# A change to a kernel

A Trainium2 kernel in Tile. Each change is traced through the code before it is run; then its result is given, and at the end why.

## The inputs

From the reference program:

~~~python
D_MODEL = 1024
BATCH = 1
SEQ = 2048
DEPTH = 1
MIX_WIDTH = D_MODEL
CONV_WIDTH = MIX_WIDTH // 2
SGU_WIDTH = MIX_WIDTH - CONV_WIDTH
HEAD_DIM = 64
CONV_HEADS = CONV_WIDTH // HEAD_DIM
SGU_HEADS = SGU_WIDTH // HEAD_DIM
CONV_K = 3
CHUNK = 128
IN_COLS = 3 * CONV_WIDTH + 2 * SGU_WIDTH
D_FF = ((8 * D_MODEL // 3 + 255) // 256) * 256
N_MOD = 6
EPS = 1e-6
kernel_name = "hybrid_shortconv_chunked_sgu_adaln"
_first_inputs = setup_inputs
_narrow_inputs = setup_inputs
_drawn_inputs = setup_inputs
def setup_inputs(seed: int = 0) -> dict:
    key = jax.random.key(seed)
    ks = jax.random.split(key, 20)
    f32 = jnp.float32
    nrm = lambda k, shape, scale: jax.random.normal(k, shape, f32) * scale
    gain = lambda k, shape: 1.0 + 0.02 * jax.random.normal(k, shape, f32)
    return {
        "x": nrm(ks[0], (BATCH, SEQ, D_MODEL), 1.0),
        "c": nrm(ks[1], (BATCH, D_MODEL), 1.0),
        "w_mod": nrm(ks[2], (DEPTH, D_MODEL, N_MOD * D_MODEL), D_MODEL ** -0.5),
        "b_mod": nrm(ks[3], (DEPTH, N_MOD * D_MODEL), 0.01),
        "norm_mix": gain(ks[4], (DEPTH, D_MODEL)),
        "w_in": nrm(ks[5], (DEPTH, D_MODEL, IN_COLS), D_MODEL ** -0.5),
        "conv_w": nrm(ks[6], (DEPTH, CONV_K, CONV_WIDTH), CONV_K ** -0.5),
        "v_norm": gain(ks[7], (DEPTH, SGU_WIDTH)),
        "w_s": nrm(ks[8], (DEPTH, SGU_HEADS, CHUNK, CHUNK), CHUNK ** -0.5),
        "b_s": gain(ks[9], (DEPTH, SGU_HEADS, CHUNK)),
        "out_norm_a": gain(ks[10], (DEPTH, CONV_WIDTH)),
        "out_norm_b": gain(ks[11], (DEPTH, SGU_WIDTH)),
        "w_out": nrm(ks[12], (DEPTH, MIX_WIDTH, D_MODEL), MIX_WIDTH ** -0.5),
        "norm_ffn": gain(ks[13], (DEPTH, D_MODEL)),
        "w_up": nrm(ks[14], (DEPTH, D_MODEL, 2 * D_FF), D_MODEL ** -0.5),
        "w_down": nrm(ks[15], (DEPTH, D_FF, D_MODEL), D_FF ** -0.5),
        "norm_final": gain(ks[16], (D_MODEL,)),
    }
def setup_inputs(seed=0):
    import zlib
    import numpy as np
    out = dict(_first_inputs(seed))
    spreads = {}
    factors = {'b_mod': 3.433,
     'norm_mix': 3.884,
     'v_norm': 8.0,
     'b_s': 8.0,
     'out_norm_a': 7.032,
     'out_norm_b': 7.067,
     'norm_ffn': 4.388,
     'norm_final': 2.906}
    for name, (base, spread) in spreads.items():
        noise = np.random.default_rng([zlib.crc32(name.encode()), seed]).standard_normal(out[name].shape)
        drawn = base * np.exp(spread * noise) if base else spread * noise
        out[name] = __import__('jax').numpy.asarray(drawn.astype(out[name].dtype))
    for name, factor in factors.items():
        out[name] = (out[name] * factor).astype(out[name].dtype)
    return out
def setup_inputs(seed=0):
    out = dict(_narrow_inputs(seed))
    wider = {'v_norm': 6.12, 'b_s': 4.27, 'out_norm_a': 3.33, 'out_norm_b': 3.36, 'norm_final': 3.24}
    for name, times in wider.items():
        mean = out[name].mean()
        out[name] = (mean + times * (out[name] - mean)).astype(out[name].dtype)
    return out
def setup_inputs(seed=0):
    import zlib
    import numpy as np
    out = dict(_drawn_inputs(seed))
    spreads = {}
    factors = {}
    for name, (base, spread) in spreads.items():
        noise = np.random.default_rng([zlib.crc32(name.encode()), seed]).standard_normal(out[name].shape)
        drawn = base * np.exp(spread * noise) if base else spread * noise
        out[name] = __import__('jax').numpy.asarray(drawn.astype(out[name].dtype))
    for name, factor in factors.items():
        out[name] = (out[name] * factor).astype(out[name].dtype)
    return out
~~~

## The kernel

This version passes the check below.

~~~python
from contextlib import ExitStack, nullcontext
import concourse.bass as bass
import concourse.tile as tile
from concourse import mybir
from concourse.masks import make_identity
from concourse._compat import with_exitstack
F32 = mybir.dt.float32
F32R = mybir.dt.float32r
AF = mybir.ActivationFunctionType
ALU = mybir.AluOpType
P = 128
S = 2048
D = 1024
CW = 512
FF = 2816
HD = 64
NH = 8
Q = 512
NQ = S // Q
NB = 2
QB = NQ // NB
KT = D // P
CT = CW // P
NJ = FF // P
NPR = NJ // 2
EPS = 1e-6
HS = 0.375 ** 0.2
V_NMIX, V_NFFN, V_NFIN, V_ONA, V_ONB, V_CW, V_BMOD, V_BS = 0, 8, 16, 24, 28, 32, 44, 92
NVEC = 100
U_CONV, U_V, U_U, U_OUT, U_FF = 0, 12, 16, 20, 28
NU = U_FF + 3 * NJ
LEFT = {"P1": "A11", "P2": "A12", "P3": "S4", "P4": "A22", "P5": "S1", "P6": "S2", "P7": "S3"}
RIGHT = {"P1": "B11", "P2": "B21", "P3": "B22", "P4": "T4", "P5": "T1", "P6": "T2", "P7": "T3"}
RIGHTS = tuple(RIGHT.values())
@with_exitstack
def trunk_kernel(
    ctx: ExitStack,
    tc: tile.TileContext,
    xT: bass.AP,
    crow: bass.AP,
    wpair: bass.AP,
    wmodT: bass.AP,
    vecs: bass.AP,
    vnorm: bass.AP,
    wsT: bass.AP,
    wts: bass.AP,
    outT: bass.AP,
):
    nc = tc.nc
    const = ctx.enter_context(tc.tile_pool(name="const", bufs=1))
    pool = ctx.enter_context(tc.tile_pool(name="pool", bufs=1))
    psum = ctx.enter_context(tc.tile_pool(name="psum", bufs=8, space=bass.MemoryType.PSUM))
    gd = [{n: tc.dram_tile([P, NB, Q], F32, name=f"gd_{p}_{n}") for n in RIGHTS} for p in range(NPR)]
    sd = [tc.dram_tile([P, 4, 512], F32, name=f"sd_{p}") for p in range(NPR)]
    hd = [{n: tc.dram_tile([P, 4, Q], F32, name=f"hd_{b}_{n}") for n in RIGHTS} for b in range(NB)]
    xd = [[tc.dram_tile([P, 4, Q], F32, name=f"xd_{b}_{k}") for k in range(4)] for b in range(NB)]
    rd = [[tc.dram_tile([P, Q], F32, name=f"rd_{b}_{i}") for i in range(QB)] for b in range(NB)]
    def ps_tile(name):
        return psum.tile([P, Q], F32, tag="ps", name=name)
    def panel(name, shape, dt=F32R):
        return pool.tile(shape, dt, tag="panel", name=name, bufs=14)
    def xslot(name, shape, dt=F32):
        return pool.tile(shape, dt, tag="x", name=name, bufs=4)
    def wslot(name):
        return pool.tile([P, 2, 512], F32R, tag="w", name=name, bufs=6)
    def rawslot(name):
        return pool.tile([P, 1024], F32, tag="raw", name=name, bufs=4)
    def tmx(name):
        return pool.tile([P, Q + 2], F32, tag="t", name=name, bufs=17)
    def tmp(name):
        return tmx(name)[:, :Q]
    vec = const.tile([P, NVEC], F32, name="vec")
    ident = const.tile([P, P], F32, name="ident")
    ones_r = {n: const.tile([P, P], F32R, name=f"ones_{n}") for n in (D, CW)}
    for n, ones in ones_r.items():
        nc.vector.memset(ident, 1.0 / n)
        nc.vector.tensor_copy(ones, ident)
    ones_d = ones_r[D].bitcast(F32)
    eps_t = const.tile([P, 1], F32, name="eps_t")
    nc.vector.memset(eps_t, EPS * HS ** -2)
    make_identity(nc, ident)
    mod = const.tile([P, 48], F32, name="mod")
    gain = const.tile([P, 2, KT], F32, name="gain")
    halo = const.tile([P, CT, 2], F32, name="halo")
    nc.vector.memset(halo, 0.0)
    vn_b = const.tile([P, CW], F32, name="vn_b")
    def vcol(i):
        return vec[:, i:i + 1]
    def gcol(dt):
        return mod[:, 40 + dt:41 + dt]
    def rsqrt_into(r, ms, n):
        nc.scalar.activation(r, ms, AF.Abs_reciprocal_sqrt, bias=eps_t, scale=HS ** -2)
        y = tmp("y")[:, :n]
        a = tmp("a")[:, :n]
        nc.vector.tensor_mul(y, r, r)
        nc.vector.scalar_tensor_tensor(out=y, in0=ms, scalar=EPS, in1=y, op0=ALU.add, op1=ALU.mult)
        nc.vector.scalar_tensor_tensor(
            out=a, in0=y, scalar=-10.0 / 3.0 * HS ** 2, in1=y, op0=ALU.add, op1=ALU.mult
        )
        nc.vector.scalar_tensor_tensor(out=r, in0=a, scalar=5.0 * HS ** 4, in1=r, op0=ALU.add, op1=ALU.mult)
    def square_into(acc, src, first, add=None):
        if first:
            square = nc.scalar.activation(acc, src, AF.Square)
        else:
            sq = tmp("sq")[:, :src.shape[-1]]
            square = nc.scalar.activation(sq, src, AF.Square)
            (add or nc.vector).tensor_add(acc, acc, sq)
        return square.ins
    def rms_finish(ms, n, name):
        r = tmp(f"R_{name}")[:, :n]
        rsqrt_into(r, ms, n)
        return r
    def rms_sum(sums, name, add=None):
        total = sums[0]
        for t in sums[1:]:
            (add or nc.gpsimd).tensor_add(total, total, t)
        hi, lo = [pool.tile([P, Q + 2], F32R, tag="t", name=f"{k}_{name}", bufs=17)[:, :Q] for k in ("hi", "lo")]
        nc.scalar.copy(hi, total)
        nc.vector.tensor_sub(lo, total, hi.bitcast(F32))
        return hi, lo
    def rms_rows(halves, n, name):
        ms = ps_tile(f"ms_{name}")
        for k, h in enumerate(halves):
            nc.tensor.matmul(ms, ones_r[n], h, start=k == 0, stop=k == 1)
        return rms_finish(ms, Q, name)
    def split(dst, src, sub=None):
        nc.scalar.copy(dst[:, 0, :], src)
        (sub or nc.vector).tensor_sub(dst[:, 1, :], src, dst[:, 0, :].bitcast(F32))
    last = {}
    def load_raw(u, name):
        raw = rawslot(f"raw_{name}")
        last["load"] = nc.sync.dma_start(raw, wts[u]).ins
        return raw
    def halves(u, name, slot=None):
        raw = load_raw(u, name)
        out = []
        for k in range(2):
            w = (slot or wslot)(f"w_{name}_{k}")
            split(w, raw[:, k * 512:k * 512 + 512])
            out.append(w)
        return out
    def mm3(ps, l_hi, l_lo, r_hi, r_lo, start, stop, onto=False):
        nc.tensor.matmul(ps, l_hi, r_hi, start=start, stop=False, skip_group_check=onto)
        nc.tensor.matmul(ps, l_hi, r_lo, start=False, stop=False, skip_group_check=onto)
        nc.tensor.matmul(ps, l_lo, r_hi, start=False, stop=stop, skip_group_check=onto)
    def project(ps, ws, hq, kts=range(KT)):
        for kt in kts:
            w = ws[kt // 4]
            ksl = slice(kt % 4 * P, kt % 4 * P + P)
            mm3(ps, w[:, 0, ksl], w[:, 1, ksl], hq[kt][:, 0, :], hq[kt][:, 1, :], kt == 0, kt == KT - 1)
    cw = xslot("cw", [P, 2, D])
    cb = cw[:, 0, :]
    def add_bias(t):
        nc.vector.tensor_add(mod[:, t:t + 1], mod[:, t:t + 1], vcol(V_BMOD + t))
    def modulation(t, w):
        nc.vector.scalar_tensor_tensor(
            out=w, in0=w, scalar=1.0, in1=cb, op0=ALU.mult, op1=ALU.mult, accum_out=mod[:, t:t + 1]
        )
        add_bias(t)
    def gains(i, g0, kt):
        nc.vector.scalar_tensor_tensor(
            out=gain[:, i, kt:kt + 1], in0=mod[:, 24 * i + 8 + kt:24 * i + 9 + kt], scalar=1.0,
            in1=vcol(g0 + kt), op0=ALU.add, op1=ALU.mult,
        )
    todo = list(range(16, 48))
    def more_modulation(n):
        for _ in range(min(n, len(todo))):
            t = todo.pop(0)
            raw = rawslot(f"wm_{t}")
            nc.sync.dma_start(raw, wmodT[t - 16])
            modulation(t, raw)
            if 32 <= t < 40:
                gains(1, V_NFFN, t - 32)
    def scaled(dst, src, r, i, kt):
        nc.vector.scalar_tensor_tensor(
            out=dst, in0=src, scalar=gain[:, i, kt:kt + 1], in1=r, op0=ALU.mult, op1=ALU.mult
        )
    def shifted(h, u, i, kt):
        sh = mod[:, 24 * i + kt:24 * i + kt + 1]
        nc.scalar.activation(h[:, 0, :], u, AF.Identity, bias=sh)
        nc.vector.scalar_tensor_tensor(
            out=h[:, 1, :], in0=u, scalar=sh, in1=h[:, 0, :].bitcast(F32), op0=ALU.add, op1=ALU.subtract
        )
    def load_x(q):
        xs = []
        for kt in range(KT):
            xt = tmx(f"xin_{q}_{kt}")[:, :Q]
            nc.sync.dma_start(xt, xT[q, :, kt, :])
            xs.append(xt)
        return xs
    def x_squares(q, xs, add=None):
        acc = tmp(f"acc_sx_{q}")
        for kt in range(KT):
            square_into(acc, xs[kt], kt == 0, add)
        return acc
    def hi_lo_views(name, n):
        out = []
        for k in range(n // 2):
            t = panel(f"{name}_{k}", [P, 2, 2, Q])
            out += [t[:, 0], t[:, 1]]
        return out
    class Inputs:
        def __init__(self, q):
            self.q, self.h, self.t = q, [], None
        def add(self, src, r, kt, busy=False):
            if kt % 2 == 0:
                self.t = panel(f"h_{self.q}_{kt}", [P, 2, 2, Q])
            h = self.t[:, kt % 2]
            if busy:
                nc.gpsimd.tensor_mul(src, src, r)
                nc.scalar.activation(src, src, AF.Identity, bias=mod[:, kt:kt + 1], scale=gain[:, 0, kt:kt + 1])
                split(h, src)
            else:
                u = tmp(f"u_{self.q}_{kt}")
                scaled(u, src, r, 0, kt)
                shifted(h, u, 0, kt)
            self.h.append(h)
            return h
    class Conv:
        def __init__(self, b):
            self.b = b
            self.ya = None
            self.begun = set()
        def gate(self, ct, i, cg, hc, bg):
            b = self.b
            if self.ya is None:
                self.ya = [xslot(f"ya_{b}_{k}", [P, 4, Q]) for k in range(QB)]
                self.acc = [tmp(f"acc_sa_{b}_{k}") for k in range(QB)]
            cgs = tmp(f"cg_{b}_{ct}_{i}")
            nc.scalar.copy(cgs, cg)
            z = tmx(f"z_{b}_{ct}_{i}")
            nc.vector.tensor_copy(z[:, 0:2], halo[:, ct, :])
            nc.vector.tensor_mul(z[:, 2:], hc, cgs)
            nc.vector.tensor_copy(halo[:, ct, :], z[:, Q:Q + 2])
            t = tmp(f"cv_{b}_{ct}_{i}")
            nc.scalar.mul(t, z[:, 0:Q], vcol(V_CW + ct))
            for k in (1, 2):
                nc.vector.scalar_tensor_tensor(
                    out=t, in0=z[:, k:k + Q], scalar=vcol(V_CW + 4 * k + ct), in1=t,
                    op0=ALU.mult, op1=ALU.add,
                )
            y = self.ya[i][:, ct, :]
            nc.vector.tensor_mul(y, bg, t)
            square_into(self.acc[i], y, i not in self.begun)
            self.begun.add(i)
        def total(self):
            self.sums = [rms_sum([acc], f"a{self.b}_{i}") for i, acc in enumerate(self.acc)]
        def normalise(self, i):
            r = rms_rows(self.sums[i], CW, f"a{self.b}_{i}")
            for ct in range(CT):
                nc.vector.tensor_mul(self.ya[i][:, ct, :], self.ya[i][:, ct, :], r)
        def split(self, i):
            views = hi_lo_views(f"ya_{self.b}_{i}", CT)
            for ct in range(CT):
                scaled_split(views[ct], self.ya[i][:, ct, :], vcol(V_ONA + ct))
            return views
    def scaled_split(h, src, col):
        nc.scalar.mul(h[:, 0, :], src, col)
        nc.vector.scalar_tensor_tensor(
            out=h[:, 1, :], in0=src, scalar=col, in1=h[:, 0, :].bitcast(F32), op0=ALU.mult, op1=ALU.subtract
        )
    def token_rms(t, name):
        n = Q // P
        ms = pool.tile([P, n], F32, tag="ms", name=f"ms_{name}", bufs=1)
        for c in range(n):
            sq = tmp(f"sq_{name}")
            nc.scalar.activation(sq, t[:, c, :], AF.Square, accum_out=ms[:, c:c + 1])
        nc.vector.tensor_scalar_mul(ms, ms, 1.0 / CW)
        r = pool.tile([P, n], F32, tag="rt", name=f"rt_{name}", bufs=2)
        rsqrt_into(r, ms, n)
        return r
    def token_major(u0, hqs, outs, name, after=lambda kt: None):
        pss = [[ps_tile(f"{name}_{i}_{c}") for c in range(Q // P)] for i in range(len(hqs))]
        for kt in range(KT):
            if kt % 2 == 0:
                ws = halves(u0 + kt // 2, f"{name}_{kt // 2}")
            w = ws[kt % 2]
            for i, hq in enumerate(hqs):
                for c in range(Q // P):
                    csl = slice(c * P, c * P + P)
                    mm3(pss[i][c], hq[kt][:, 0, csl], hq[kt][:, 1, csl], w[:, 0, :], w[:, 1, :],
                        kt == 0, kt == KT - 1)
            after(kt)
        for i, out in enumerate(outs):
            for c in range(Q // P):
                nc.scalar.activation(out[:, c, :], pss[i][c], AF.Gelu_apprx_tanh)
    def spatial_gate(u, vn, ws_sb, name):
        for hp in range(NH // 2):
            ps = ps_tile(f"mx_{name}_{hp}").rearrange("p (h c d) -> p h c d", h=2, d=HD)
            for k in range(2):
                h = 2 * hp + k
                dsl = slice(h * HD, h * HD + HD)
                nc.tensor.matmul(ps[:, k], ws_sb[:, h * P:h * P + P], vn[:, :, dsl], start=True, stop=True)
            for k in range(2):
                h = 2 * hp + k
                dsl = slice(h * HD, h * HD + HD)
                nc.vector.scalar_tensor_tensor(
                    out=u[:, :, dsl], in0=ps[:, k], scalar=vcol(V_BS + h), in1=u[:, :, dsl],
                    op0=ALU.add, op1=ALU.mult,
                )
        r = token_rms(u, f"y_{name}")
        for c in range(Q // P):
            nc.vector.tensor_scalar_mul(u[:, c, :], u[:, c, :], r[:, c:c + 1])
    def channel_major(y, name):
        out = hi_lo_views(f"yb_{name}", CT)
        for ct in range(CT):
            ps = ps_tile(f"tr_{name}_{ct}")
            for c in range(Q // P):
                csl = slice(c * P, c * P + P)
                nc.tensor.transpose(ps[:, csl], y[:, c, ct * P:ct * P + P], ident)
            scaled_split(out[ct], ps, vcol(V_ONB + ct))
        return out
    def spatial_weights(dst):
        nc.sync.dma_start(dst.rearrange("p (h i) -> p h i", h=NH), wsT)
        nc.gpsimd.affine_select(
            out=dst.rearrange("p (h i) -> p h i", h=NH), in_=dst.rearrange("p (h i) -> p h i", h=NH),
            compare_op=ALU.is_ge, fill=0.0, base=0, pattern=[[0, NH], [1, P]], channel_multiplier=-1,
        )
    def mixer(b, hT, conv, ws_sb, step):
        vn = [panel(f"v_{b}_{i}", [P, 4, Q], F32) for i in range(QB)]
        conv.total()
        token_major(U_V, hT, vn, f"v{b}", lambda kt: (more_modulation(2), step()))
        for i in range(QB):
            conv.normalise(i)
        for i, v in enumerate(vn):
            r = token_rms(v, f"v{b}_{i}")
            for c in range(Q // P):
                nc.vector.scalar_tensor_tensor(
                    out=v[:, c, :], in0=v[:, c, :], scalar=r[:, c:c + 1], in1=vn_b, op0=ALU.mult, op1=ALU.mult
                )
        us = [panel(f"u_{b}_{i}", [P, 4, Q], F32) for i in range(QB)]
        y = []
        token_major(U_U, hT[:1], us[:1], f"u{b}_0", lambda kt: (more_modulation(1), step()))
        spatial_gate(us[0], vn[0], ws_sb, f"{b}_0")
        y.append(conv.split(0))
        def after(kt):
            step()
            if kt == 5:
                y[0] += channel_major(us[0], f"{b}_0")
        token_major(U_U, hT[1:], us[1:], f"u{b}_1", after)
        spatial_gate(us[1], vn[1], ws_sb, f"{b}_1")
        y.append(conv.split(1))
        return y, lambda: channel_major(us[1], f"{b}_1")
    def out_proj(b, y, late, step):
        xt = [xslot(f"x1_{b}_{k}", [P, 2, 2, Q]) for k in range(4)]
        for k in range(4):
            for d in range(2):
                nc.sync.dma_start(xt[k][:, d], xT[QB * b:QB * b + QB, :, 2 * k + d, :].rearrange("q p c -> p q c"))
        x1 = [xt[dt // 2][:, dt % 2] for dt in range(KT)]
        for i in range(QB):
            acc = tmp(f"s1_{b}_{i}")
            for dt in range(KT):
                ws = halves(U_OUT + dt, f"o{b}_{i}_{dt}")
                ps = ps_tile(f"o{b}_{i}_{dt}")
                project(ps, ws, y[i])
                x = x1[dt][:, i]
                nc.vector.scalar_tensor_tensor(
                    out=x, in0=ps, scalar=mod[:, 16 + dt:17 + dt], in1=x, op0=ALU.mult, op1=ALU.add
                )
                nc.sync.dma_start(xd[b][dt // 2][:, 2 * (dt % 2) + i, :], x)
                if dt < KT - 1:
                    square_into(acc, x, dt == 0)
                else:
                    sq = tmp("sq")
                    nc.scalar.activation(sq, x, AF.Square)
                if (i, dt) == (0, 1):
                    y[1] += late()
                step()
            late_rms.append((b, i, rms_sum([acc, sq], f"1{b}_{i}")))
    late_rms = []
    def finish_rms():
        for b, i, sums in late_rms:
            r = rms_rows(sums, D, f"1{b}_{i}")
            nc.sync.dma_start(rd[b][i], r)
        late_rms.clear()
    class Late:
        def __init__(self):
            self.stores = []
        def put(self, dst, t):
            self.stores.append((dst, t))
        def flush(self):
            with tc.issue_after(last["load"]):
                for dst, t in self.stores:
                    nc.sync.dma_start(dst, t)
            self.stores = []
    def ffn_inputs(b):
        late = Late()
        def put(name, kt, t):
            late.put(hd[b][name][:, kt, :], t)
        def get(i, kt):
            t = tmp(f"b_{b}_{i}_{kt}")
            nc.sync.dma_start(t, xd[b][kt // 2][:, 2 * (kt % 2) + i, :])
            return t
        def scale(i, t):
            nc.gpsimd.tensor_mul(t, t, rs[i])
        def shift(kt, t):
            nc.scalar.activation(
                t, t, AF.Identity, bias=mod[:, 24 + kt:25 + kt], scale=gain[:, 1, kt:kt + 1]
            )
        rs = [tmp(f"r_{b}_{i}") for i in range(QB)]
        for i in range(QB):
            nc.sync.dma_start(rs[i], rd[b][i])
        yield
        for kt in range(4):
            late.flush()
            b11, t1 = get(0, kt), get(1, kt)
            yield
            scale(0, b11)
            scale(1, t1)
            yield
            shift(kt, b11)
            shift(kt, t1)
            put("B11", kt, b11)
            t2 = get(1, kt + 4)
            yield
            late.flush()
            nc.gpsimd.tensor_sub(t1, t1, b11)
            put("T1", kt, t1)
            scale(1, t2)
            yield
            late.flush()
            shift(kt + 4, t2)
            put("B22", kt, t2)
            b21 = get(0, kt + 4)
            yield
            late.flush()
            scale(0, b21)
            yield
            shift(kt + 4, b21)
            put("B21", kt, b21)
            nc.gpsimd.tensor_sub(t2, t2, t1)
            put("T2", kt, t2)
            yield
            late.flush()
            nc.gpsimd.tensor_sub(b11, t2, b11)
            put("T3", kt, b11)
            yield
            late.flush()
            nc.gpsimd.tensor_sub(b21, b21, t2)
            put("T4", kt, b21)
            yield
        late.flush()
    def down_sums():
        late = Late()
        def get(p, name):
            t = tmp(f"{name}_d{p}")
            u = U_FF + 3 * (2 * p + int(name[2]) - 1) + 2
            nc.sync.dma_start(t, wts[u][:, 512 * (int(name[1]) - 1):][:, :512])
            return t
        def put(p, name, t):
            late.put(sd[p][:, ("S2", "S1", "S4", "S3").index(name), :], t)
        for p in range(NPR):
            a21, a22, a11 = [get(p, n) for n in ("A21", "A22", "A11")]
            nc.gpsimd.tensor_add(a21, a21, a22)
            put(p, "S1", a21)
            nc.gpsimd.tensor_sub(a11, a21, a11)
            put(p, "S2", a11)
            yield
            late.flush()
            nc.gpsimd.tensor_sub(a22, a22, a11)
            put(p, "S3", a22)
            a12 = get(p, "A12")
            nc.gpsimd.tensor_sub(a12, a12, a11)
            put(p, "S4", a12)
            yield
            late.flush()
    ORDER_UP = ("P1", "P5", "P6", "P2", "P7", "P3", "P4")
    BACKGROUND_0, BACKGROUND_1 = (1, 2, 4, 5), (2, 5)
    ORDER_DOWN = ("P1", "P6", "P7", "P4", "P5", "P3", "P2")
    class Panel:
        def __init__(self, b):
            self.b, self.t = b, {}
        def load(self, name):
            self.raw = []
            for kt in range(4):
                raw = tmp(f"raw_{name}_{self.b}_{kt}")
                nc.sync.dma_start(raw, hd[self.b][name][:, kt, :])
                self.raw.append(raw)
        def split(self, name):
            self.t[name] = hi_lo_views(f"{name}_{self.b}", 4)
            for kt in range(4):
                split(self.t[name][kt], self.raw[kt])
        def steps(self):
            for p in ORDER_UP:
                self.load(RIGHT[p])
                yield
                self.split(RIGHT[p])
                yield
    class Up:
        def __init__(self, b, j, t):
            self.b, self.j, self.t = b, j, t
            self.w, self.ps = {}, {}
            self.rg, self.ru = [load_raw(U_FF + 3 * j + k, f"gu{b}_{j}_{k}") for k in range(2)]
            self.sx = {}
        def put(self, name, src):
            if name[0] == "A":
                self.w[name] = wslot(f"{name}_{self.b}_{self.j}")
            else:
                k = "S1S2S3S4".index(name) // 4
                if k not in self.sx:
                    self.sx[k] = xslot(f"ws_{self.b}_{self.j}_{k}", [P, 2, 2, 512], F32R)
                self.w[name] = self.sx[k][:, int(name[1]) % 2]
            split(self.w[name], src)
        def weights(self, p):
            a11, a12, a21, a22 = self.rg[:, :512], self.rg[:, 512:], self.ru[:, :512], self.ru[:, 512:]
            if p == "P1":
                self.put("A11", a11)
                nc.gpsimd.tensor_add(a21, a21, a22)
                nc.gpsimd.tensor_sub(a11, a21, a11)
            elif p == "P5":
                self.put("S1", a21)
                nc.gpsimd.tensor_sub(a21, a22, a11)
            elif p == "P6":
                self.put("S2", a11)
            elif p == "P2":
                self.put("A12", a12)
                nc.gpsimd.tensor_sub(a12, a12, a11)
            elif p == "P7":
                self.put("S3", a21)
            elif p == "P3":
                self.put("S4", a12)
            else:
                self.put("A22", a22)
        def product(self, p):
            n = f"{self.b}_{self.j}"
            bank = {"P5": "d", "P3": "d", "P2": "e"}.get(p, "a")
            first = p in ("P1", "P5", "P2")
            if first:
                self.ps[bank] = ps_tile(f"gu{n}_{bank}")
            ps = self.ps[bank]
            w, t = self.w[LEFT[p]], self.t[RIGHT[p]]
            for kt in range(4):
                ksl = slice(kt * P, kt * P + P)
                mm3(ps, w[:, 0, ksl], w[:, 1, ksl], t[kt][:, 0, :], t[kt][:, 1, :],
                    first and kt == 0, kt == 3, not first)
            return getattr(self, "after_" + p)()
        def copy(self, name, bank):
            t = tmp(f"{name}_{self.b}_{self.j}")
            return t, nc.scalar.copy(t, self.ps[bank]).ins
        def after_P1(self):
            self.s, ins = self.copy("s", "a")
            return ins
        def after_P5(self):
            self.c22, ins = self.copy("c22", "d")
            return ins
        def after_P6(self):
            self.u, ins = self.copy("u", "a")
            return ins
        def after_P2(self):
            nc.vector.tensor_add(self.s, self.ps["e"], self.s)
            return nc.scalar.activation(self.s, self.s, AF.Silu).ins
        def after_P7(self):
            return nc.vector.tensor_add(self.c22, self.ps["a"], self.c22).ins
        def after_P3(self):
            nc.vector.tensor_add(self.u, self.ps["d"], self.u)
            nc.scalar.activation(self.u, self.u, AF.Silu)
            return nc.vector.tensor_mul(self.c22, self.c22, self.u).ins
        def after_P4(self):
            return nc.vector.tensor_mul(self.s, self.ps["a"], self.s).ins
    class Pair:
        def __init__(self, b, p, t):
            self.b, self.p = b, p
            self.us = [Up(b, 2 * p + k, t) for k in range(2)]
        def weights(self, prod):
            for u in self.us:
                u.weights(prod)
        def product(self, prod):
            for u in self.us:
                ins = u.product(prod)
            return ins
        def put(self, name, g):
            nc.sync.dma_start(gd[self.p][name][:, self.b, :], g)
        def sums(self):
            (b11, t1), (b21, b22) = [(u.s, u.c22) for u in self.us]
            nc.gpsimd.tensor_sub(t1, t1, b11)
            self.t2 = tmp(f"t2_{self.b}_{self.p}")
            nc.gpsimd.tensor_sub(self.t2, b22, t1)
        def stores(self):
            (b11, t1), (b21, b22) = [(u.s, u.c22) for u in self.us]
            for name, g in (("B11", b11), ("B21", b21), ("B22", b22), ("T1", t1), ("T2", self.t2)):
                self.put(name, g)
            nc.gpsimd.tensor_sub(b11, self.t2, b11)
            nc.gpsimd.tensor_sub(b21, b21, self.t2)
        def last_stores(self):
            self.put("T3", self.us[0].s)
            self.put("T4", self.us[1].s)
    def ups(panels, begin, backgrounds):
        todo = [(b, p) for b in range(NB) for p in range(NPR)]
        pair, before = begin, None
        for n, (b, p) in enumerate(todo):
            after = Pair(*todo[n + 1], panels[todo[n + 1][0]].t) if n + 1 < len(todo) else None
            bg = backgrounds[b]
            due = pair.due
            for k, prod in enumerate(ORDER_UP):
                ins = pair.product(prod)
                with tc.issue_after(ins):
                    if k == 0 and due:
                        pair.weights(due)
                    if k and after:
                        after.weights(ORDER_UP[k - 1])
                if p == NPR - 1 and b + 1 < NB:
                    if k:
                        panels[b + 1].split(RIGHT[ORDER_UP[k - 1]])
                    panels[b + 1].load(RIGHT[prod])
                elif p == 0 and b and k == 0:
                    panels[b].split(RIGHT[ORDER_UP[-1]])
                if before:
                    if k == 0:
                        before.sums()
                    if k == 3:
                        with tc.issue_after(last["load"]):
                            before.stores()
                    if k == 5:
                        with tc.issue_after(last["load"]):
                            before.last_stores()
                if k in (BACKGROUND_0, BACKGROUND_1)[b]:
                    next(bg, None)
            if after:
                after.due = ORDER_UP[-1]
            if p == NPR - 1:
                for _ in bg:
                    pass
            before, pair = pair, after
        return before
    def down(last_pair):
        x, ps = [[] for _ in range(NB)], {}
        fs = [Finish(b, x[b]) for b in range(NB)]
        def left(prod, p):
            w = wslot(f"{LEFT[prod]}_d{p}")
            name = LEFT[prod]
            if name[0] == "A":
                src = wts[U_FF + 3 * (2 * p + int(name[2]) - 1) + 2][:, 512 * (int(name[1]) - 1):][:, :512]
            else:
                src = sd[p][:, ("S2", "S1", "S4", "S3").index(name), :]
            raw = tmp(f"raw_{name}_d{p}")
            last["load"] = nc.sync.dma_start(raw, src).ins
            split(w, raw)
            return w
        def right(prod, p):
            t = panel(f"{RIGHT[prod]}_d{p}", [P, 2, NB * Q])
            raw = rawslot(f"raw_{RIGHT[prod]}_d{p}")
            nc.sync.dma_start(raw, gd[p][RIGHT[prod]].rearrange("p b q -> p (b q)"))
            split(t, raw)
            return [t[:, :, b * Q:b * Q + Q] for b in range(NB)]
        def products(prod, p, b, w, t, first, ss=range(4)):
            for s in ss:
                ssl = slice(s * P, s * P + P)
                mm3(ps[b, s], w[:, 0, ssl], w[:, 1, ssl], t[:, 0, :], t[:, 1, :],
                    first and p == 0, p == NPR - 1, not first)
        def update(b, s, hi, i):
            dt = s + 4 * hi
            nc.vector.scalar_tensor_tensor(
                out=x[b][dt][:, i], in0=ps[b, s], scalar=gcol(dt), in1=x[b][dt][:, i], op0=ALU.mult, op1=ALU.add
            )
        lands = {"P1": (0, 0), "P6": (0, 1), "P7": (1, 1), "P4": (1, 0), "P5": (1, 1), "P3": (0, 1)}
        early = {("P1", p): (left("P1", p), right("P1", p)) for p in range(3)}
        last_pair.sums()
        last_pair.stores()
        last_pair.last_stores()
        for prod in ORDER_DOWN[:-1]:
            first = prod in ("P1", "P5")
            if first:
                for b in range(NB):
                    for s in range(4):
                        ps[b, s] = ps_tile(f"d_{prod}_{b}_{s}")
            for p in range(NPR):
                w, t = early.pop((prod, p), None) or (left(prod, p), right(prod, p))
                for b in range(NB):
                    products(prod, p, b, w, t[b], first)
                if prod == "P1" and 2 <= p < 10:
                    b, k = (p - 2) % 2, (p - 2) // 2
                    xt = (panel if b else xslot)(f"x2_{b}_{k}", [P, 2, 2, Q], F32)
                    with tc.issue_after(last["load"]):
                        nc.sync.dma_start(xt.rearrange("p a q c -> p (a q) c"), xd[b][k])
                    x[b] += [xt[:, 0], xt[:, 1]]
                if p in (3, 7) and prod in ("P5", "P3"):
                    fs[p // 4].squares(int(prod == "P3"), range(4, KT))
            for b in range(NB):
                for s in range(4):
                    update(b, s, *lands[prod])
        lag = 6
        rights, lefts = {}, {}
        for n in range(NPR + lag):
            while len(rights) < min(n + 3, NPR):
                rights[len(rights)] = right("P2", len(rights))
            for b in range(NB):
                p = n - b * lag
                for k in range(5 if n == NPR + 1 else 3):
                    if 0 <= p + k < NPR and (b, p + k) not in lefts:
                        lefts[b, p + k] = left("P2", p + k)
                if p == 0:
                    for s in range(4):
                        ps[b, s] = ps_tile(f"d_P2_{b}_{s}")
                if 0 <= p < NPR - 3 * b:
                    products("P2", p, b, lefts[b, p], rights[p][b], True)
            if n == 0:
                for f in fs:
                    f.squares(1, range(4))
                    f.add_up(1)
            if n in (2, 4):
                fs[n // 2 - 1].normalise(1)
            if n == NPR - 1:
                for s in range(4):
                    update(0, s, 0, 0)
                    fs[0].square(0, s)
                fs[0].add_up(0, nc.vector)
            if n == NPR + 1:
                fs[0].normalise(0, spare=True)
        for s in range(4):
            for p in range(NPR - 3, NPR):
                products("P2", p, 1, lefts[1, p], rights[p][1], True, [s])
            update(1, s, 0, 0)
            fs[1].square(0, s)
            if s < 3:
                nc.vector.tensor_add(fs[1].sums[0][0], fs[1].sums[0][0], fs[1].sums[0][s + 1])
        ms = ps_tile("ms_last")
        nc.tensor.matmul(ms, ones_d, fs[1].sums[0][0], start=True, stop=False)
        nc.tensor.matmul(ms, ones_d, fs[1].sums[0][4], start=False, stop=True)
        fs[1].normalise(0, rms_finish(ms, Q, "last"))
    class Finish:
        def __init__(self, b, x):
            self.b, self.x, self.sums, self.total = b, x, {}, {}
        def add_up(self, i, add=None):
            self.total[i] = rms_sum(self.sums[i], f"f{self.b}_{i}", add)
        def square(self, i, dt):
            sq = tmp("sq")
            nc.scalar.activation(sq, self.x[dt][:, i], AF.Square)
            self.sums.setdefault(i, []).append(sq)
        def squares(self, i, dts=range(KT)):
            acc = tmp(f"sf_{self.b}_{i}")
            for dt in dts:
                square_into(acc, self.x[dt][:, i], dt == dts[0], nc.gpsimd)
            self.sums.setdefault(i, []).append(acc)
        def normalise(self, i, r=None, spare=False):
            if r is None:
                r = rms_rows(self.total[i], D, f"f{self.b}_{i}")
            for dt in range(KT):
                xi = self.x[dt][:, i]
                if spare:
                    nc.scalar.mul(xi, xi, vcol(V_NFIN + dt))
                    nc.gpsimd.tensor_mul(xi, xi, r)
                else:
                    nc.vector.scalar_tensor_tensor(
                        out=xi, in0=xi, scalar=vcol(V_NFIN + dt), in1=r, op0=ALU.mult, op1=ALU.mult
                    )
                nc.sync.dma_start(outT[QB * self.b + i, :, dt, :], xi)
    def start():
        n = 8
        nc.scalar.activation(mod[:, 0:1], eps_t, AF.Silu)
        c_sb = rawslot("c_sb")[:1, :]
        nc.sync.dma_start(c_sb, crow)
        xs = load_x(0)
        nc.sync.dma_start(vec, vecs)
        cps = [ps_tile(f"c_{k}") for k in range(2)]
        for k in range(2):
            nc.tensor.matmul(cps[k], ones_d[:1, :], c_sb[:, k * Q:k * Q + Q], start=True, stop=True)
        ms = ps_tile("ms_x0")
        conv = Conv(0)
        pss = [ps_tile(f"c0_{u}_0") for u in range(n)]
        acc = tmp("sx_0")
        for kt in range(KT):
            square = square_into(acc, xs[kt], kt == 0)
            if kt in (3, 5):
                k = (kt - 3) // 2
                with tc.issue_after(square):
                    nc.scalar.activation(cb[:, k * Q:k * Q + Q], cps[k], AF.Silu, scale=float(D))
        nc.tensor.matmul(ms, ones_d, acc, start=True, stop=True)
        h0 = Inputs(0)
        for kt in range(KT):
            pair = xslot(f"wp_{kt}", [P, 2, D])
            nc.sync.dma_start(pair, wpair[kt])
            raw = rawslot(f"raw_c0_k{kt}")
            nc.sync.dma_start(
                raw.rearrange("p (u c) -> p u c", u=n),
                wts[U_CONV:U_CONV + n, :, kt * P:kt * P + P].rearrange("u p c -> p u c"),
            )
            if kt == 0:
                nc.gpsimd.tensor_mul(pair[:, 0, :], pair[:, 0, :], cb)
                nc.scalar.activation(pair[:, 0, :], pair[:, 0, :], AF.Copy, accum_out=mod[:, 0:1])
            else:
                with tc.issue_after(head) if kt == 1 else nullcontext():
                    modulation(kt, pair[:, 0, :])
            with tc.issue_after(head) if kt == 1 else nullcontext():
                modulation(8 + kt, pair[:, 1, :])
            gains(0, V_NMIX, kt)
            w = panel(f"c0_k{kt}", [P, 2, 1024])
            split(w, raw, nc.gpsimd)
            if kt == 0:
                r = rms_finish(ms, Q, "x0")
                with tc.issue_after(nc.cur_bb.bb.instructions[-1]):
                    add_bias(0)
            h = h0.add(xs[kt], r, kt)
            head = nc.cur_bb.bb.instructions[-1]
            for u in range(n):
                sl = slice(u * P, u * P + P)
                mm3(pss[u], w[:, 0, sl], w[:, 1, sl], h[:, 0, :], h[:, 1, :], kt == 0, kt == KT - 1)
        xs = []
        for k in range(2):
            half = panel(f"x_1_{k}", [P, 4, Q], F32)
            nc.sync.dma_start(half, xT[1, :, 4 * k:4 * k + 4, :])
            xs += [half[:, t, :] for t in range(4)]
        total = rms_sum([x_squares(1, xs)], "x1")
        row = {(u, 0): ps for u, ps in enumerate(pss)}
        def unit(u, i, h, ws=None):
            ws = ws or halves(U_CONV + u, f"c0_{u}_{i}")
            row[u, i] = ps_tile(f"c0_{u}_{i}")
            project(row[u, i], ws, h)
        def gate(ct, i):
            conv.gate(ct, i, *[row[3 * ct + k, i] for k in range(3)])
        gate(0, 0)
        gate(1, 0)
        unit(8, 0, h0.h)
        r = rms_rows(total, D, "x1")
        h1 = Inputs(1)
        for kt in range(KT):
            h1.add(xs[kt], r, kt)
        gate(2, 0)
        spatial_weights(cw[:, 1, :])
        nc.sync.dma_start(vn_b, vnorm.partition_broadcast(P))
        for u in (9, 10, 11):
            unit(u, 0, h0.h)
        gate(3, 0)
        for u in (9, 10, 11, 8, 6, 7, 0, 1, 2, 3, 4, 5):
            unit(u, 1, h1.h)
            more_modulation(1)
            if u in (11, 7, 2, 5):
                gate(u // 3, 1)
        return [h0.h, h1.h], conv, cw[:, 1, :]
    def prepare(b, hT):
        for i in range(QB):
            q = QB * b + i
            with tc.issue_after(last["load"]):
                xs = load_x(q)
            yield
            h = Inputs(q)
            hT.append(h.h)
            acc = tmp(f"sx_{q}")
            for kt in range(KT):
                square_into(acc, xs[kt], kt == 0, nc.gpsimd)
                yield
            total = rms_sum([acc], f"x{q}")
            for _ in range(4):
                yield
            r = rms_rows(total, D, f"x{q}")
            for kt in range(KT):
                h.add(xs[kt], r, kt, True)
                yield
    def restart(b, hT, step):
        conv = Conv(b)
        ws_sb = xslot(f"ws_{b}", [P, D])
        spatial_weights(ws_sb)
        for ct in range(CT):
            ws = [halves(U_CONV + 3 * ct + k, f"c{b}_{ct}_{k}") for k in range(3)]
            for i in range(QB):
                row = []
                for k in range(3):
                    ps = ps_tile(f"c{b}_{3 * ct + k}_{i}")
                    project(ps, ws[k], hT[i])
                    row.append(ps)
                conv.gate(ct, i, *row)
                step()
            if ct == 0:
                finish_rms()
        return hT, conv, ws_sb
    def stepper(g, n=1):
        return lambda: [next(g, None) for _ in range(n)]
    hT, conv, ws_sb = start()
    h0, hT = hT, []
    def later():
        for _ in range(14):
            yield
        yield from prepare(1, hT)
    g = later()
    y, late = mixer(0, h0, conv, ws_sb, stepper(g))
    out_proj(0, y, late, stepper(g, 2))
    for _ in g:
        pass
    g = ffn_inputs(0)
    step = stepper(g)
    restart_step = lambda: None if late_rms else step()
    hT, conv, ws_sb = restart(1, hT, restart_step)
    y, late = mixer(1, hT, conv, ws_sb, stepper(g, 2))
    for _ in g:
        pass
    panels = [Panel(b) for b in range(NB)]
    def begin():
        yield from panels[0].steps()
    g = begin()
    out_proj(1, y, late, stepper(g))
    for _ in g:
        pass
    first = Pair(0, 0, panels[0].t)
    for prod in ORDER_UP:
        first.weights(prod)
    first.due = None
    def inputs():
        finish_rms()
        yield from ffn_inputs(1)
    down(ups(panels, first, [inputs(), down_sums()]))
def _columns(a):
    return a.reshape(-1, P).T
def _k_tiles(w):
    return w.reshape(-1, P, w.shape[1]).transpose(1, 0, 2)
def _layouts(x, c, w_mod, b_mod, norm_mix, w_in, conv_w, v_norm, w_s, b_s,
             out_norm_a, out_norm_b, w_out, norm_ffn, w_up, w_down, norm_final):
    import numpy as np
    units = []
    for ct in range(CT):
        for k in (1, 2, 0):
            o = k * CW + ct * P
            units.append(_k_tiles(w_in[0][:, o:o + P]))
    for o in (2048, 1536):
        for k in range(4):
            units.append(_k_tiles(w_in[0][2 * k * P:(2 * k + 2) * P, o:o + CW]))
    for dt in range(KT):
        units.append(_k_tiles(w_out[0][:, dt * P:dt * P + P]))
    for j in range(NJ):
        units.append(_k_tiles(w_up[0][:, j * P:j * P + P]))
        units.append(_k_tiles(w_up[0][:, FF + j * P:FF + j * P + P]))
        units.append(w_down[0][j * P:j * P + P])
    pairs = w_mod[0].T.reshape(6, KT, P, D)[:2].transpose(1, 2, 0, 3)
    vecs = np.concatenate(
        [_columns(norm_mix[0]), _columns(norm_ffn[0]), _columns(norm_final), _columns(out_norm_a[0]),
         _columns(out_norm_b[0]), _columns(conv_w[0].reshape(-1)), _columns(b_mod[0]), b_s[0].T], axis=1)
    return {
        "xT": x[0].T.reshape(KT, P, NQ, Q).transpose(2, 1, 0, 3),
        "crow": c[0],
        "wpair": pairs,
        "wmodT": w_mod[0].T.reshape(48, P, D)[16:],
        "vecs": vecs,
        "vnorm": v_norm[0],
        "wsT": w_s[0].transpose(2, 0, 1),
        "wts": np.stack([u.reshape(P, 1024) for u in units]),
    }
def kernel(**inputs):
    import numpy as np
    import concourse.bacc as bacc
    from concourse.bass_utils import run_bass_kernel_spmd
    nc = bacc.Bacc("TRN2", target_bir_lowering=False, num_devices=1, dynamic_dma_scratch_size=1024)
    arrays, args = {}, []
    for name, a in _layouts(**{k: np.asarray(v) for k, v in inputs.items()}).items():
        a = np.ascontiguousarray(a)
        arrays[f"in_{name}"] = a
        args.append(nc.dram_tensor(f"in_{name}", a.shape, mybir.dt.from_np(a.dtype), kind="ExternalInput").ap())
    out = nc.dram_tensor("outT", (NQ, P, KT, Q), F32, kind="ExternalOutput").ap()
    with tile.TileContext(nc) as tc:
        trunk_kernel(tc, *args, out)
    r = run_bass_kernel_spmd(nc, [arrays], core_ids=[0])
    got = r.results[0]["outT"]
    return np.ascontiguousarray(got.transpose(0, 3, 2, 1)).reshape(1, S, D)
~~~

## The check

Each version is built for the chip and then run in the instruction-level simulator with its race detector on. The run must end, and the outputs must be finite and agree with the reference within bounds. A version can fail by a data race, a semaphore race, a deadlock, NaN or inf, wrong values, a read of memory that it has not written, or a refusal by the build. The simulator fills memory that was never written with NaN and refuses most reads of bytes that still belong to an earlier tile. Tile gives a tile its slot at its first write; tiles of one tag take their slots in the order in which the code first writes them, while other ready work may be reordered; a deadlock over slots is found when the kernel is built. The race detector takes semaphore waits and drains, with what follows from them, as order. Queue order serves between TensorE's matmuls and transposes, except in the row-tile case below; on another engine it does not order a compute instruction's write after an earlier compute instruction's read, whatever the distance. It also counts as data races, when nothing orders them, two engines on one PSUM bank and 32-partition quadrant, reads included; two matmuls from different row tiles of one tiling mode into one bank and quadrant; and two Pool instructions in which different Q7 cores both read or both write the same 16 partitions, the cores being counted from each operand's start partition. A wait on an engine's compute instruction covers its earlier compute instructions. Most reads of SBUF or PSUM bytes last written under another tensor's name are refused, padding included.

## Change 1, to the kernel above

~~~diff
--- before.py
+++ after.py
@@ -681,11 +681,11 @@
         lag = 6
         rights, lefts = {}, {}
         for n in range(NPR + lag):
-            while len(rights) < min(n + 3, NPR):
+            while len(rights) < min(n + (4 if n < 4 else 3), NPR):
                 rights[len(rights)] = right("P2", len(rights))
             for b in range(NB):
                 p = n - b * lag
-                for k in range(5 if n == NPR + 1 else 3):
+                for k in range(5 if n == NPR + 1 or n < 4 else 3):
                     if 0 <= p + k < NPR and (b, p + k) not in lefts:
                         lefts[b, p + k] = left("P2", p + k)
                 if p == 0:
@@ -693,12 +693,12 @@
                         ps[b, s] = ps_tile(f"d_P2_{b}_{s}")
                 if 0 <= p < NPR - 3 * b:
                     products("P2", p, b, lefts[b, p], rights[p][b], True)
-            if n == 0:
-                for f in fs:
-                    f.squares(1, range(4))
-                    f.add_up(1)
             if n in (2, 4):
-                fs[n // 2 - 1].normalise(1)
+                fs[n // 2 - 1].squares(1, range(4))
+            if n in (3, 5):
+                fs[n // 2 - 1].add_up(1)
+            if n in (6, 8):
+                fs[n // 2 - 3].normalise(1)
             if n == NPR - 1:
                 for s in range(4):
                     update(0, s, 0, 0)
@@ -711,11 +711,11 @@
                 products("P2", p, 1, lefts[1, p], rights[p][1], True, [s])
             update(1, s, 0, 0)
             fs[1].square(0, s)
-            if s < 3:
-                nc.vector.tensor_add(fs[1].sums[0][0], fs[1].sums[0][0], fs[1].sums[0][s + 1])
+            if s in (1, 2):
+                nc.vector.tensor_add(fs[1].sums[0][0], fs[1].sums[0][0], fs[1].sums[0][s])
         ms = ps_tile("ms_last")
-        nc.tensor.matmul(ms, ones_d, fs[1].sums[0][0], start=True, stop=False)
-        nc.tensor.matmul(ms, ones_d, fs[1].sums[0][4], start=False, stop=True)
+        for k in (0, 3, 4):
+            nc.tensor.matmul(ms, ones_d, fs[1].sums[0][k], start=k == 0, stop=k == 4)
         fs[1].normalise(0, rms_finish(ms, Q, "last"))
     class Finish:
         def __init__(self, b, x):
@@ -812,13 +812,16 @@
         unit(8, 0, h0.h)
         r = rms_rows(total, D, "x1")
         h1 = Inputs(1)
-        for kt in range(KT):
-            h1.add(xs[kt], r, kt)
-        gate(2, 0)
-        spatial_weights(cw[:, 1, :])
-        nc.sync.dma_start(vn_b, vnorm.partition_broadcast(P))
-        for u in (9, 10, 11):
-            unit(u, 0, h0.h)
+        for u in (9, 10, 11, None):
+            for _ in range(2):
+                kt = len(h1.h)
+                h1.add(xs[kt], r, kt)
+            if u:
+                unit(u, 0, h0.h)
+            if u == 9:
+                gate(2, 0)
+                spatial_weights(cw[:, 1, :])
+                nc.sync.dma_start(vn_b, vnorm.partition_broadcast(P))
         gate(3, 0)
         for u in (9, 10, 11, 8, 6, 7, 0, 1, 2, 3, 4, 5):
             unit(u, 1, h1.h)
@@ -894,6 +897,8 @@
         first.weights(prod)
     first.due = None
     def inputs():
+        for _ in range(2):
+            yield
         finish_rms()
         yield from ffn_inputs(1)
     down(ups(panels, first, [inputs(), down_sums()]))
~~~

### Trace

1. The hunks in order.
   - P2 prefetch: `rights` runs four ahead while `n < 4` (tags "panel", 14, and "raw", 4). `lefts` runs five ahead while `n < 4` (tags "w", 6, and "t", 17).
   - Block after the products: `squares(1, range(4))` at n = 2, 4, `add_up(1)` at 3, 5, `normalise(1)` at 6, 8 (tag "t", PSUM tag "ps", 8).
   - Tail: `sums[0][0]` gathers entries 1 and 2 only; three matmuls into `ms_last` use entries 0, 3, 4.
   - `start()`: the eight `h1.add` calls are spread two at a time among units 9, 10, 11; `gate(2, 0)`, `spatial_weights` and the `vn_b` load come after unit 9.
   - `inputs()`: two bare yields before `finish_rms()`.

2. Constants: NJ = 2816/128 = 22, NPR = 11, lag = 6, so n runs 0..16. b=0 takes p = n, b=1 takes p = n − 6.

3. Do the "w" slots suffice? At n=0, lefts (0,0)..(0,4); n=1 adds (0,5); n=2 adds (0,6), and for b=1 p = −4, k=4 gives (1,0); n=3 adds (0,7) and, with p = −3, (1,1). At n=3 the live ones are (0,3)..(0,7), (1,0), (1,1): seven against six slots. The seventh, (1,1), waits for (0,3), which `products("P2", 3, 0, ...)` frees; those matmuls need nothing of (1,1). Its raw tile in "t" does get its first write ahead of the wait. At n=4 and 5 nothing new is loaded; n=6 adds (0,8) and (1,2), with (0,6), (0,7), (0,8), (1,0), (1,1), (1,2) live: six. This delays but does not close a cycle.

4. Do the "panel" slots suffice? Four hold `x2_1_k`, leaving ten. A right p < 8 lives from its load to n = p + 6. At n=3 rights 0..6 are live (7); at n=6, 0..8 (9). It fits.

5. Are the squares at n=2 and 4 taken from final x? They read dt 0..3, column i=1, landed by P6 and P3 `(0, 1)`; both `update` loops precede the n loop. `total[1]` is written at n = 3, 5 and read at 6, 8; the indices `n // 2 - 3` give 0 and 1. Data order is sound.

6. Is there a PSUM bank for the moved `normalise(1)`? It calls `rms_rows`, which takes `ps_tile(f"ms_{name}")`, [128, 512] fp32, a whole 2 KiB bank; the Trainium skill's PSUM page gives 8 banks per partition and the pool has bufs=8. At n=0 four banks go to `d_P2_0_s`. At n=6, p == 0 for b=1, so four more go to `d_P2_1_s`, and `if 0 <= p < NPR - 3 * b` (0 < 8) writes them in that same trip, before `if n in (6, 8)` is reached. All eight banks are then held: ps[0, s] until `update(0, s, 0, 0)` at n == 10, ps[1, s] until the tail. `ms_f0_1` is the ninth tile of the tag. In the old place, n = 2 and 4, only four banks were held.

7. Can it merely wait? Tiles of "ps" are first written in code order, so ms_f0_1 cannot go before d_P2_1; it needs a bank that only `update(0, s, 0, 0)` frees. That update needs the products of b=0 for p = 7..10. Their PSUM tiles are already allocated, so those matmuls could be placed ahead of the ms matmul if their operands can be loaded.

8. Can their operands be loaded? `left` does `raw = tmp(...)`, tag "t", then a DMA and `split`. By n=6, lefts (0,0)..(0,8) exist. Left (0,9) is created at n=7 and (0,10) at n=8, both after `normalise(1)` of n=6. That call runs `rms_finish`: `r = tmp(f"R_{name}")`, first written by `nc.scalar.activation(r, ms, ...)`, then `y` and `a`, all in "t". So R_f0_1 precedes raw_A12_d9 in the first-write order of "t". It is not a matter of how many of the 17 slots are free; the order itself holds the raw back.

9. The cycle: R_f0_1's first write needs the ms matmul; the matmul needs a bank; the bank needs `update(0, s, 0, 0)`; that needs `products("P2", 9, 0, ...)`; those need left (0,9); its raw needs its first write in "t", which comes after R_f0_1. Is there a way out through ps[1, s]? These take products up to p = 10 of b=1 and are read only in the tail by `update(1, s, 0, 0)`, later still; no other tile holds a bank. Could left (0,9) have been loaded earlier? At n=3 the widened k reaches only p + 4 = 7, and at n=6 p + 2 = 8. No. The cycle closes on every schedule. At n=8 the same happens again for fs[1].

10. Tail: `fs[1].sums[0]` holds the accumulator of dt 4..7 at index 0 (P5, p = 7), then squares at 1..4. At s=1 entry 1 is added, at s=2 entry 2; at matmul time entry 0 covers 0, 1, 2, and 3 and 4 go in separately. Start is at k=0, stop at k=4; no term is lost or doubled.

11. `start()`: the list has four entries, two adds each, kt = 0..7, in order with the even-kt panel creation. `gate(2, 0)` reads rows 6, 7 (from `pss`) and 8 (unit 8, before). Banks at unit 9: c0_6, c0_7, c0_8, ms_x1 and c0_9, with gates 0 and 1 having freed six; enough. `unit(u, 1, h1.h)` comes after all eight adds. `spatial_weights` writes `cw[:, 1, :]`, while the later modulation reads `cb = cw[:, 0, :]`; disjoint. It closes.

12. `inputs()`: does `hd[1]` finish before `panels[1].load`? `ffn_inputs` yields 1 + 4 × 9 = 37 times; with two more, 39, so the 40th `next` completes it, with the final `late.flush()`. Pairs p = 0..9 give 4 × 10 = 40 at k = 1, 2, 4, 5. The load of B11 at p = 10, k = 0 follows. It closes exactly. `finish_rms()` now runs at the third `next`, k=4 of the first pair, where the "e" banks are free after P2 and four "hi"/"lo" tiles plus six copies sit in the 17 "t" slots; no cycle there.

13. Weighing: one fault, in the block moved to n = 6 and 8. The ninth PSUM tile waits for banks whose release depends on weight loads queued behind its own R tile in "t". It does not depend on timing, and a slot cycle is found when the kernel is built, before any value or race can show. The other hunks close. The forecast is a deadlock at build.

Verdict before the run: it deadlocks (chance of passing: 4 in 100).

### Result

The version deadlocked.

~~~text
DeadlockException: Deadlock detected!
Tile ms_f0_1_14377 (needed by I-14378, InstMatmult from kernel.py::124) is waiting for a slot of tag 'ps' of pool 'psum' (bufs=8); all of that tag's slots are held by d_P2_0_0_14181, d_P2_0_1_14182, d_P2_0_2_14183, d_P2_0_3_14184, d_P2_1_0_14361, d_P2_1_1_14362, d_P2_1_2_14363, d_P2_1_3_14364.
If the tiles on a line above must be live at the same time, raise bufs= for their tag or give some of them another tag.
  line 951, in kernel: with tile.TileContext(nc) as tc:
~~~

## Trying a fix

Steps 6 to 9 found this: `ms_f0_1_14377`, wanted by `I-14378`, is the ninth "ps" tile beside `d_P2_0_0` to `d_P2_0_3` and `d_P2_1_0` to `d_P2_1_3`. Both `normalise(1)` calls must precede n = 6; n = 8 has the same slip.

~~~diff
--- before.py
+++ after.py
@@ -698,6 +698,6 @@
             if n in (3, 5):
                 fs[n // 2 - 1].add_up(1)
-            if n in (6, 8):
-                fs[n // 2 - 3].normalise(1)
+            if n in (4, 5):
+                fs[n - 4].normalise(1)
             if n == NPR - 1:
                 for s in range(4):
~~~

At n = 4 and 5 only the four `d_P2_0` banks are held, so `ms_f0_1` and `ms_f1_1` find banks and free them before `d_P2_1` is first written. `total[1]` exists by then: fs[0] from n = 3, fs[1] just above at n = 5. The R tiles now precede the raws of n = 6 without needing them. The remaining risk is a fault in the tail that the deadlock hid; its three sums look complete. Chance of passing: 90 in 100.

The patched version passed the check.

The run confirms that the build ends and every check passes; nothing ran on a chip. The patch cures the fault and gives up the distance to n = 6 and 8: fs[1]'s `add_up(1)` and `normalise(1)` now share trip 5. "must precede n = 6" is too strong: `update(0, s, 0, 0)` at n = 10 also frees banks. By the code "n = 8 has the same slip" is wrong as well: eight banks are held there too, but the raws of lefts (0, 9) and (0, 10) come at n = 7 and at the top of n = 8, ahead of `R_f1_1` in "t", and rights 9 and 10 are also loaded by then. So `ms_f1_1` could wait there for that update; neither run tests this. The other hunks passed together, none tested alone.

## Why change 1 failed

Tiles of one tag are first written in code order, by the check's text; so a tile must not need a slot whose release waits on work queued behind that tile, or behind a tile that depends on it, in any tag. The link through "t" rests on the code alone, since the message names just "ps". Before the change, `normalise(1)` at n=2 and 4 ran before b=1 took its four banks.

On a chip. The build stops while the instructions are being ordered, so no program exists and nothing reaches a chip.

The trace in hindsight. The forecast was right, and step 6 decided it: "`ms_f0_1` is the ninth tile of the tag". Steps 7 to 9 supply why waiting cannot end at n = 6. The last sentence of step 9 is false: at n = 8 the loads that `update(0, s, 0, 0)` still needs are queued before the moved block, so that cycle does not close there. Step 13 repeats the slip where it places the fault at n = 8 too. The passing run moved the two `normalise(1)` calls alone, which bears out step 13 on the other hunks: the wider prefetch of steps 3 and 4, the tail of step 10, the interleaving of step 11 and the two yields of step 12 all stayed in the patched version and passed together.

To carry over. When a block that takes a PSUM tile moves to a later trip of a pipelined loop, count the banks held at that trip, and check whether whatever frees one waits behind a tile that the moved block writes first, in whichever tag.
